# A change to a kernel

A Trainium2 kernel in Tile for eight cores. Each change is traced through the code before it is run; then its result is given, and at the end why.

## The reference

~~~python
import jax, jax.numpy as jnp
from jax import lax
import numpy as np
D_MODEL = 1024
BATCH = 1
SEQ = 1024
DEPTH = 2
N_MIXERS = 2
RMS_EPS = 1e-6
SB_HEADS = 8
SB_HEAD_DIM = D_MODEL // SB_HEADS
SB_WIDTH = SB_HEADS * SB_HEAD_DIM
Q_BLOCK = 128
HG_HEAD_K = 128
HG_HEADS = D_MODEL // HG_HEAD_K
HG_HEAD_V = D_MODEL // HG_HEADS
HG_KEY_WIDTH = HG_HEADS * HG_HEAD_K
HG_VALUE_WIDTH = HG_HEADS * HG_HEAD_V
CHUNK = 64
kernel_name = "hybrid_stickbreaking_hgrn2_trunk"
def rms_norm(x, gain):
    xf = x.astype(jnp.float32)
    y = xf * lax.rsqrt(jnp.mean(xf * xf, axis=-1, keepdims=True) + RMS_EPS)
    return (y * gain.astype(jnp.float32)).astype(x.dtype)
def split_heads(t, n_heads):
    b, s, _ = t.shape
    return t.reshape(b, s, n_heads, -1).transpose(0, 2, 1, 3)
def merge_heads(t):
    b, h, s, d = t.shape
    return t.transpose(0, 2, 1, 3).reshape(b, s, h * d)
def stick_breaking_attention(q, k, v):
    seq = q.shape[2]
    scale = q.shape[-1] ** -0.5
    outs = []
    for blk in range(seq // Q_BLOCK):
        start = blk * Q_BLOCK
        end = start + Q_BLOCK
        qb = q[:, :, start:end]
        kb = k[:, :, :end]
        vb = v[:, :, :end]
        z = jnp.einsum('bhtd,bhsd->bhts', qb, kb).astype(jnp.float32) * scale
        t_idx = start + jnp.arange(Q_BLOCK)[:, None]
        s_idx = jnp.arange(end)[None, :]
        causal = s_idx < t_idx
        log_beta = jax.nn.log_sigmoid(z)
        log_skip_j = jnp.where(causal, jax.nn.log_sigmoid(-z), 0.0)
        log_skip = lax.cumsum(log_skip_j, axis=3, reverse=True) - log_skip_j
        weights = jnp.where(causal, jnp.exp(log_beta + log_skip), 0.0)
        outs.append(jnp.einsum('bhts,bhsd->bhtd', weights.astype(vb.dtype), vb))
    return jnp.concatenate(outs, axis=2)
def hgrn2_chunkwise(q, log_f, k, i):
    b, h, s, dk = q.shape
    dv = i.shape[-1]
    n = s // CHUNK
    def to_chunks(a):
        return a.astype(jnp.float32).reshape(b, h, n, CHUNK, a.shape[-1]).transpose(2, 0, 1, 3, 4)
    qc, gc, kc, ic = to_chunks(q), to_chunks(log_f), to_chunks(k), to_chunks(i)
    incl = jnp.tril(jnp.ones((CHUNK, CHUNK), dtype=bool))[None, None, :, :, None]
    def step(state, xs):
        qb, gb, kb, ib = xs
        g_cum = jnp.cumsum(gb, axis=2)
        rel = g_cum[:, :, :, None, :] - g_cum[:, :, None, :, :]
        decay = jnp.exp(jnp.where(incl, rel, -jnp.inf))
        scores = jnp.einsum('bhtd,bhsd,bhtsd->bhts', qb, kb, decay)
        o_intra = jnp.einsum('bhts,bhsv->bhtv', scores, ib)
        o_inter = jnp.einsum('bhtd,bhdv->bhtv', qb * jnp.exp(g_cum), state)
        g_last = g_cum[:, :, -1:, :]
        new_state = (jnp.exp(g_last[:, :, 0, :])[..., None] * state
                     + jnp.einsum('bhsd,bhsv->bhdv', kb * jnp.exp(g_last - g_cum), ib))
        return new_state, o_intra + o_inter
    state0 = jnp.zeros((b, h, dk, dv), jnp.float32)
    _, oc = lax.scan(step, state0, (qc, gc, kc, ic))
    return oc.transpose(1, 2, 0, 3, 4).reshape(b, h, s, dv).astype(i.dtype)
def stick_breaking_layer(h, norm_gain, w_in, q_gain, k_gain, w_out):
    u = rms_norm(h, norm_gain)
    proj = u @ w_in
    q, k, v, gate = jnp.split(proj, 4, axis=-1)
    q = rms_norm(split_heads(q, SB_HEADS), q_gain)
    k = rms_norm(split_heads(k, SB_HEADS), k_gain)
    v = split_heads(v, SB_HEADS)
    o = merge_heads(stick_breaking_attention(q, k, v))
    return (o * jax.nn.silu(gate)) @ w_out
def hgrn2_layer(h, norm_gain, w_in, o_gain, w_out, lower_bound):
    u = rms_norm(h, norm_gain)
    proj = u @ w_in
    q, f_pre, i, gate = jnp.split(
        proj, [HG_KEY_WIDTH, 2 * HG_KEY_WIDTH, 2 * HG_KEY_WIDTH + HG_VALUE_WIDTH], axis=-1)
    q = split_heads(jax.nn.silu(q), HG_HEADS)
    f_pre = split_heads(f_pre, HG_HEADS).astype(jnp.float32)
    lb = lower_bound.astype(jnp.float32).reshape(HG_HEADS, 1, HG_HEAD_K)
    log_f = jnp.logaddexp(jnp.log(lb), jnp.log1p(-lb) + jax.nn.log_sigmoid(f_pre))
    k_in = -jnp.expm1(log_f)
    o = hgrn2_chunkwise(q, log_f, k_in, split_heads(i, HG_HEADS))
    o = merge_heads(rms_norm(o, o_gain))
    return (o * jax.nn.silu(gate)) @ w_out
def setup_float32(seed: int = 0) -> dict:
    key = jax.random.key(0)
    ks = jax.random.split(key, 12)
    n_a = (DEPTH + 1) // 2
    n_b = DEPTH // 2
    def normal(k, shape, scale):
        return jax.random.normal(k, shape, jnp.float32) * scale
    return {
        "x": normal(ks[0], (BATCH, SEQ, D_MODEL), 1.0),
        "sb_norm": 1.0 + normal(ks[1], (n_a, D_MODEL), 0.02),
        "sb_w_in": normal(ks[2], (n_a, D_MODEL, 4 * SB_WIDTH), D_MODEL ** -0.5),
        "sb_q_gain": 1.0 + normal(ks[3], (n_a, SB_HEAD_DIM), 0.02),
        "sb_k_gain": 1.0 + normal(ks[4], (n_a, SB_HEAD_DIM), 0.02),
        "sb_w_out": normal(ks[5], (n_a, SB_WIDTH, D_MODEL), SB_WIDTH ** -0.5),
        "hg_norm": 1.0 + normal(ks[6], (n_b, D_MODEL), 0.02),
        "hg_w_in": normal(ks[7], (n_b, D_MODEL, 2 * HG_KEY_WIDTH + 2 * HG_VALUE_WIDTH), D_MODEL ** -0.5),
        "hg_o_gain": 1.0 + normal(ks[8], (n_b, HG_HEAD_V), 0.02),
        "hg_w_out": normal(ks[9], (n_b, HG_VALUE_WIDTH, D_MODEL), HG_VALUE_WIDTH ** -0.5),
        "hg_lb_logits": normal(ks[10], (DEPTH, HG_KEY_WIDTH), 0.1),
    }
def reference_float32(x, sb_norm, sb_w_in, sb_q_gain, sb_k_gain, sb_w_out,
              hg_norm, hg_w_in, hg_o_gain, hg_w_out, hg_lb_logits):
    lb_p = jax.nn.softmax(hg_lb_logits.astype(jnp.float32), axis=0)
    lb_table = jnp.cumsum(lb_p, axis=0) - lb_p[0]
    h = x
    for layer in range(DEPTH):
        j = layer // N_MIXERS
        if layer % N_MIXERS == 0:
            h = h + stick_breaking_layer(h, sb_norm[j], sb_w_in[j], sb_q_gain[j],
                                         sb_k_gain[j], sb_w_out[j])
        else:
            h = h + hgrn2_layer(h, hg_norm[j], hg_w_in[j], hg_o_gain[j], hg_w_out[j],
                                lb_table[layer])
    return h
_drawn_inputs = setup_float32
def setup_float32(seed=0):
    import zlib
    import numpy as np
    out = dict(_drawn_inputs(seed))
    spreads = {}
    factors = {'sb_norm': 4.118,
     'sb_q_gain': 8.0,
     'sb_k_gain': 8.0,
     'hg_norm': 3.879,
     'hg_o_gain': 5.51,
     'hg_lb_logits': 8.0}
    for name, (base, spread) in spreads.items():
        noise = np.random.default_rng([zlib.crc32(name.encode()), seed]).standard_normal(out[name].shape)
        drawn = base * np.exp(spread * noise) if base else spread * noise
        out[name] = __import__('jax').numpy.asarray(drawn.astype(out[name].dtype))
    for name, factor in factors.items():
        out[name] = (out[name] * factor).astype(out[name].dtype)
    return out
def setup_inputs():
    return {k: jnp.asarray(v).astype(jnp.bfloat16) for k, v in setup_float32(0).items()}
def reference(**inputs):
    out = reference_float32(**{k: v.astype(jnp.float32) for k, v in inputs.items()})
    return jax.tree.map(lambda v: v.astype(jnp.bfloat16), out)
~~~

## The kernel

This version passes the check below. Lines that stand in the diff are not repeated here, as marked.

~~~python
import contextlib
import numpy as np
import ml_dtypes
import concourse.bass as bass
from concourse import mybir
BF = mybir.dt.bfloat16
F32 = mybir.dt.float32
F16 = mybir.dt.float16
ALU = mybir.AluOpType
AF = mybir.ActivationFunctionType
NPBF = ml_dtypes.bfloat16
# ... lines 12 to 23 stand in the diff
    m = np.zeros((128, len(LEVELS), 64), np.float32)
    s = np.arange(128)
    for li, b in enumerate(LEVELS):
# ... lines 27 to 114 stand in the diff
            inc = cc.remote_dma_broadcast_einops(dst, src, remote_sem=s, repeat="R p f -> S p R f")
            cc.wait_inc(s, inc, acquire=[dst])
        def rstd(ss, n, cols, tag):
            m = wk.tile([128, cols], F32, name="rm" + tag)
            dve.tensor_scalar(m[:], ss, 1.0 / n, EPS, ALU.mult, ALU.add)
# ... lines 120 to 174 stand in the diff
            P = wk.tile([128, SEQ + 1], F32, name="P")
            w = wk.tile([128, SEQ], BF, name="w")
            wT = wk.tile([128, SEQ], BF, name="wT")
            dve.memset(P[:, L:L + 1], 1.0)
            parts = [(s, min(512, L - s)) for s in range(0, L, 512)][::-1]
            for s, n in parts:
                z = pZ.tile([128, 512], F32, name="z", tag="Z")
                last = s + n == L
                pe.matmul(z[:, 0:n], lhsT=qT[:, L - 128:L], rhs=kT[:, s:s + n], start=True, stop=not last)
                if last:
                    pe.matmul(z[:, n - 128:n], lhsT=IB[:], rhs=NEG[:], start=False, stop=True)
                act.activation(C[:, s:s + n], z[:, 0:n], AF.Sigmoid, scale=-scale)
                cr = C[:, s:s + n][:, ::-1]
# ... lines 188 to 193 stand in the diff
                pw = pT.tile([128, 512], BF, name="pw", tag="T")
                for i in range(0, n, 128):
                    pe.transpose(pw[:, i:i + 128], w[:, s + i:s + i + 128], IB[:])
# ... lines 197 to 270 stand in the diff
                    qv = QK[:, 0, sl].rearrange("p (n c b) -> p n c b", c=2, b=b)
                    pe.matmul(ps[c][:, l, :], lhsT=QK[:, 1, sl], rhs=qv[:, :, 1, :], start=True, stop=True)
                n = PT // (2 * b)
                tv = T[l][:].rearrange("p (n c) -> p n c", c=2)
# ... lines 275 to 298 stand in the diff
                        dve.scalar_tensor_tensor(Sn[:], S[g % 2][:], T[7][:, c:c + 1], pU[:], ALU.mult, ALU.add)
# ... lines 300 to 333 stand in the diff
~~~

## The check

Each version is built for the chip and then run in the instruction-level simulator with its race detector on. The run must end, and the outputs must be finite and agree with the reference within bounds. A version can fail by a data race, a semaphore race, a deadlock, NaN or inf, wrong values, a read of memory that it has not written, or a refusal by the build. The simulator fills memory that was never written with NaN and refuses most reads of bytes that still belong to an earlier tile. Tile gives a tile its slot at its first write; tiles of one tag take their slots in the order in which the code first writes them, while other ready work may be reordered; a deadlock over slots is found when the kernel is built. The race detector takes semaphore waits and drains, with what follows from them, as order. Queue order serves between TensorE's matmuls and transposes, except in the row-tile case below; on another engine it does not order a compute instruction's write after an earlier compute instruction's read, whatever the distance. It also counts as data races, when nothing orders them, two engines on one PSUM bank and 32-partition quadrant, reads included; two matmuls from different row tiles of one tiling mode into one bank and quadrant; and two Pool instructions in which different Q7 cores both read or both write the same 16 partitions, the cores being counted from each operand's start partition. A wait on an engine's compute instruction covers its earlier compute instructions. Most reads of SBUF or PSUM bytes last written under another tensor's name are refused, padding included.

## Change 1, to the kernel above

~~~diff
--- before.py
+++ after.py
@@ -12,12 +12,12 @@
 EPS = 1e-6
 SEQ = 1024
 LEVELS = (1, 2, 4, 8, 16, 32, 64)
+PIECES = ((0, 2), (2, 2), (4, 2), (6, 1), (7, 1))
 def input_shard_spec():
     eight = ("core_a", "core_b", "hbm")
     return {
         "sb_w_out": (None, None, eight),
         "hg_w_out": (None, None, eight),
-        "hg_norm": (None, eight),
         "hg_lb_logits": (None, eight),
     }
 def level_masks():
@@ -27,88 +27,81 @@
         odd = np.concatenate([np.arange(o, o + b) for o in range(b, 128, 2 * b)])
         m[:, li, :] = (s[:, None] // b + 1 == odd[None, :] // b) & ((s[:, None] // b) % 2 == 0)
     return m.reshape(128, -1)
+def interleave(*streams):
+    left = [[s, n, 0] for s, n in streams]
+    while left:
+        left.sort(key=lambda e: (e[2] + 0.5) / e[1])
+        e = left[0]
+        e[2] += 1
+        try:
+            next(e[0])
+        except StopIteration:
+            left.remove(e)
 def kernel(tc, ins, outs):
     nc = tc.nc
     out = outs[0]
     pe, act, dve, pool, sp = nc.tensor, nc.scalar, nc.vector, nc.gpsimd, nc.sync
-    NP = 4
-    PT = SEQ // NP
-    NB = PT // 128
     with contextlib.ExitStack() as st:
         cst = st.enter_context(tc.sbuf_pool(name="cst", bufs=1))
         big = st.enter_context(tc.sbuf_pool(name="big", bufs=1))
         wk = st.enter_context(tc.sbuf_pool(name="wk", bufs=2))
-        pA = st.enter_context(tc.psum_pool(name="pA", bufs=2))
-        pZ = st.enter_context(tc.psum_pool(name="pZ", bufs=2))
-        pT = st.enter_context(tc.psum_pool(name="pT", bufs=2))
-        pO = st.enter_context(tc.psum_pool(name="pO", bufs=2))
+        pA = st.enter_context(tc.psum_pool(name="pA", bufs=1))
+        pZ = st.enter_context(tc.psum_pool(name="pZ", bufs=1))
+        pT = st.enter_context(tc.psum_pool(name="pT", bufs=1))
+        pO = st.enter_context(tc.psum_pool(name="pO", bufs=1))
+        pX = st.enter_context(tc.psum_pool(name="pX", bufs=2))
+        pY = st.enter_context(tc.psum_pool(name="pY", bufs=2))
         def const(name, arr, eng, dt):
             t = cst.tile(list(arr.shape), dt, name=name)
             eng.dma_start(out=t[:], in_=nc.inline_tensor(arr, name="tab_" + name)[:])
             return t
         pid = sp.partition_id()
-        apid = act.partition_id()
         x = ins["x"][0]
-        xt = big.tile([128, 1024], BF, name="xt")
-        sp.dma_start(out=xt[:], in_=x[bass.ds(pid * 128, 128), :])
+        xt = [big.tile([128, 1024], BF, name="xt%d" % b, tag="xt%d" % (b % 6)) for b in range(8)]
         eye = np.eye(128, dtype=np.float32)
-        I16 = const("I16", eye.astype(np.float16), act, F16)
-        gx = cst.tile([128, 8], BF, name="gx")
-        act.dma_start(out=gx[:], in_=ins["sb_norm"][0].rearrange("(k p) -> p k", p=128))
-        W1 = big.tile([128, 8, 512], BF, name="W1")
-        w1v = ins["sb_w_in"][0].rearrange("(k p) c -> p k c", p=128)
-        for j in range(4):
-            (sp if j % 2 == 0 else act).dma_start(
-                out=W1[:, :, j * 128:(j + 1) * 128],
-                in_=w1v[:, :, bass.ds((pid if j % 2 == 0 else apid) * 128 + j * 1024, 128)])
-        I32 = const("I32", eye, act, F32)
-        IB = const("IB", eye.astype(NPBF), act, BF)
+        IB = const("IB", eye.astype(NPBF), sp, BF)
+        G = cst.tile([32, 128], BF, name="G")
+        dve.memset(G[:], 0.0)
+        act.dma_start(out=G[0:8, :], in_=ins["sb_norm"][0].rearrange("(k p) -> k p", p=128))
+        act.dma_start(out=G[8:16, :], in_=ins["hg_norm"][0].rearrange("(k p) -> k p", p=128))
+        act.dma_start(out=G[16:17, :], in_=ins["sb_q_gain"][:, :])
+        act.dma_start(out=G[17:18, :], in_=ins["sb_k_gain"][:, :])
+        act.dma_start(out=G[18:19, :], in_=ins["hg_o_gain"][:, :])
+        act.dma_start(out=G[19:21, :], in_=ins["hg_lb_logits"][:, :])
+        sp.dma_start(out=xt[0][:], in_=x[0:128, :])
+        W1r = big.tile([128, 8, 4, 128], BF, name="W1r", tag="Wr")
+        w1v = ins["sb_w_in"][0].rearrange("(k p) (j c) -> p k j c", p=128, j=4)
+        for k in range(8):
+            sp.dma_start(out=W1r[:, k], in_=w1v[:, k, :, bass.ds(pid * 128, 128)])
+        for b in range(1, 8):
+            sp.dma_start(out=xt[b][:], in_=x[b * 128:b * 128 + 128, :])
         neg = np.where(np.arange(128)[None, :] >= np.arange(128)[:, None], -1e30, 0.0)
-        NEG = const("NEG", neg.astype(np.float32).astype(NPBF), act, BF)
-        gqk = cst.tile([128, 2], BF, name="gqk")
-        act.dma_start(out=gqk[:, 0:1], in_=ins["sb_q_gain"].rearrange("a p -> p a"))
-        act.dma_start(out=gqk[:, 1:2], in_=ins["sb_k_gain"].rearrange("a p -> p a"))
-        gn = cst.tile([128, 2], BF, name="gn")
-        act.dma_start(out=gn[:, 0:1], in_=ins["hg_norm"].rearrange("a p -> p a"))
-        act.dma_start(out=gn[:, 1:2], in_=ins["hg_o_gain"].rearrange("a p -> p a"))
-        lg = cst.tile([128, 2], BF, name="lg")
-        act.dma_start(out=lg[:], in_=ins["hg_lb_logits"].rearrange("a p -> p a"))
+        NEG = const("NEG", neg.astype(np.float32).astype(NPBF), sp, BF)
         xc = big.tile([128, 8, 128], BF, name="xc")
         sp.dma_start(out=xc[:], in_=x.rearrange("(b p) d -> p b d", p=128)[:, :, bass.ds(pid * 128, 128)])
         Wo1 = big.tile([128, 8, 128], BF, name="Wo1")
         sp.dma_start(out=Wo1[:], in_=ins["sb_w_out"][0].rearrange("(k p) c -> p k c", p=128))
-        W2 = big.tile([128, 8, 512], BF, name="W2")
-        w2v = ins["hg_w_in"][0].rearrange("(k p) c -> p k c", p=128)
-        for j in range(4):
-            sp.dma_start(out=W2[:, :, j * 128:(j + 1) * 128], in_=w2v[:, :, bass.ds(pid * 128 + j * 1024, 128)])
+        W2r = big.tile([128, 8, 4, 128], BF, name="W2r", tag="Wr")
+        w2v = ins["hg_w_in"][0].rearrange("(k p) (j c) -> p k j c", p=128, j=4)
+        for k in range(8):
+            sp.dma_start(out=W2r[:, k], in_=w2v[:, k, :, bass.ds(pid * 128, 128)])
+        LM = const("LM", level_masks().astype(NPBF), sp, BF)
         Wo2 = big.tile([128, 8, 128], BF, name="Wo2")
         sp.dma_start(out=Wo2[:], in_=ins["hg_w_out"][0].rearrange("(k p) c -> p k c", p=128))
-        LM = const("LM", level_masks().astype(NPBF), sp, BF)
         mh = cst.tile([128, 8], F32, name="mh")
         dve.memset(mh[:], -0.5)
         onesb = cst.tile([128, 1], BF, name="onesb")
         dve.memset(onesb[:], 1.0)
         ones32 = cst.tile([128, 128], F32, name="ones32")
         dve.memset(ones32[:], 1.0)
-        gqkf = cst.tile([128, 2], F32, name="gqkf")
-        dve.tensor_copy(gqkf[:], gqk[:])
-        gnf = cst.tile([128, 2], F32, name="gnf")
-        dve.tensor_copy(gnf[:], gn[:])
-        ld = cst.tile([128, 2], F32, name="ld")
-        dve.tensor_tensor(ld[:, 0:1], lg[:, 1:2], lg[:, 0:1], ALU.subtract)
-        dve.tensor_tensor(ld[:, 1:2], lg[:, 0:1], lg[:, 1:2], ALU.subtract)
-        lb = cst.tile([128, 2], F32, name="lb")
-        act.activation(lb[:], ld[:], AF.Sigmoid)
-        uT = big.tile([128, 8, 8, 128], F16, name="uT")
-        oga = big.tile([128, NP, 8, PT], BF, name="oga")
-        ssa = big.tile([128, NP, 8, NB], F32, name="ssa")
-        u2a = big.tile([128, NP, 8, PT], F16, name="u2a")
-        o2a = big.tile([128, 8, 8, 128], BF, name="o2a")
-        oua = big.tile([128, 8, 8, 128], BF, name="oua")
-        nsem = 2 + 3 * NP + 16
+        oga = [big.tile([128, 8, n * 128], BF, name="oga%d" % p) for p, (_, n) in enumerate(PIECES)]
+        u2a = [big.tile([128, 8, n * 130], F16, name="u2a%d" % p) for p, (_, n) in enumerate(PIECES)]
+        o2a = [big.tile([128, 8, n * 128], BF, name="o2a%d" % p) for p, (_, n) in enumerate(PIECES)]
+        oua = [big.tile([128, 8, n * 128], BF, name="oua%d" % p) for p, (_, n) in enumerate(PIECES)]
+        msg = [big.tile([128, n * 130], F16, name="msg%d" % p) for p, (_, n) in enumerate(PIECES)]
         cc = st.enter_context(tc.collective(
-            replica_groups=[list(range(8))], sems=nsem,
-            shared_outs=[t[:] for t in (uT, oga, ssa, u2a, o2a, oua)]))
+            replica_groups=[list(range(8))], sems=4 * len(PIECES),
+            shared_outs=[t[:] for t in oga + u2a + o2a + oua]))
         semq = list(cc.sems)
         def gather(dst, src):
             s = semq.pop(0)
@@ -120,55 +113,74 @@
             r = wk.tile([128, cols], F32, name="rr" + tag)
             pool.tensor_tensor(r[:], m[:], mh[:, 0:cols], ALU.pow)
             return r
-        junk = wk.tile([128, 1024], BF, name="junk")
-        ss0 = wk.tile([128, 1], F32, name="ss0")
-        act.activation(junk[:], xt[:], AF.Square, accum_out=ss0[:])
-        r0 = rstd(ss0[:], 1024, 1, "0")
-        u = big.tile([128, 1024], F16, name="u")
-        dve.tensor_scalar(u[:], xt[:], r0[:], None, ALU.mult)
-        pu = pT.tile([128, 8, 128], F16, name="pu", tag="T")
-        for k in range(8):
-            pe.transpose(pu[:, k, :], u[:, k * 128:(k + 1) * 128], I16[:])
-        us = big.tile([128, 8, 128], F16, name="us")
-        for h in range(2):
-            ks = slice(4 * h, 4 * h + 4)
-            dve.tensor_tensor(us[:, ks, :], pu[:, ks, :], gx[:, ks].unsqueeze(2).broadcast_to([128, 4, 128]), ALU.mult)
-            gather(uT[:, :, ks, :].rearrange("p r k t -> p r (k t)"), us[:, ks, :].rearrange("p k t -> p (k t)"))
+        I16 = cst.tile([128, 128], F16, name="I16")
+        dve.tensor_copy(I16[:], IB[:])
+        I32 = cst.tile([128, 128], F32, name="I32")
+        act.copy(I32[:], IB[:])
+        pgn = pT.tile([128, 32], BF, name="pgn", tag="T")
+        pe.transpose(pgn[:], G[:], IB[0:32, 0:32])
+        gf = cst.tile([128, 32], F32, name="gf")
+        dve.tensor_copy(gf[:], pgn[:])
+        ld = cst.tile([128, 2], F32, name="ld")
+        dve.tensor_tensor(ld[:, 0:1], gf[:, 20:21], gf[:, 19:20], ALU.subtract)
+        dve.tensor_tensor(ld[:, 1:2], gf[:, 19:20], gf[:, 20:21], ALU.subtract)
+        lb = cst.tile([128, 2], F32, name="lb")
+        act.activation(lb[:], ld[:], AF.Sigmoid)
+        W1 = big.tile([128, 8, 512], F16, name="W1")
+        W2 = big.tile([128, 8, 512], F16, name="W2")
+        def scale_w(dst, src, g0):
+            for k in range(8):
+                dve.tensor_scalar(dst[:, k, :], src[:, k].rearrange("p j c -> p (j c)"),
+                                  gf[:, g0 + k:g0 + k + 1], None, ALU.mult)
+        xT = [big.tile([128, 8, 128], BF, name="xT%d" % b) for b in range(8)]
+        rx = {}
         qT = big.tile([128, SEQ], F16, name="qT")
         kT = big.tile([128, SEQ], F16, name="kT")
         V = big.tile([128, 8, 128], BF, name="V")
-        silg = big.tile([128, SEQ], F32, name="silg")
         scale = 128.0 ** -0.5
-        def proj1_gate(h):
-            pg = pA.tile([128, 512], F32, name="pg", tag="A")
+        def prep(b):
+            px = pT.tile([128, 8, 128], BF, name="px", tag="T")
             for k in range(8):
-                pe.matmul(pg[:], lhsT=W1[:, k, 384:512], rhs=uT[:, 4 * h:4 * h + 4, k, :], start=k == 0, stop=k == 7)
-            sg = wk.tile([128, 512], F32, name="sg")
-            act.activation(sg[:], pg[:], AF.Sigmoid)
-            dve.tensor_tensor(silg[:, 512 * h:512 * h + 512], sg[:], pg[:], ALU.mult)
+                pe.transpose(px[:, k, :], xt[b][:, k * 128:(k + 1) * 128], IB[:])
+            dve.tensor_copy(xT[b][:, 0:4, :], px[:, 0:4, :])
+            act.copy(xT[b][:, 4:8, :], px[:, 4:8, :])
+            jx = wk.tile([128, 1024], BF, name="jx")
+            ssx = wk.tile([128, 1], F32, name="ssx")
+            act.activation(jx[:], xt[b][:], AF.Square, accum_out=ssx[:])
+            m = wk.tile([128, 1], F32, name="rmx")
+            dve.tensor_scalar(m[:], ssx[:], 1.0 / 1024, EPS, ALU.mult, ALU.add)
+            rx[b] = big.tile([128, 1], F32, name="rx%d" % b)
+            pool.tensor_tensor(rx[b][:], m[:], mh[:, 0:1], ALU.pow)
+        silg = {}
         def proj1(b):
-            h, j = divmod(b, 4)
             pj = pA.tile([128, 512], F32, name="pj", tag="A")
             for k in range(8):
-                pe.matmul(pj[:, 0:384], lhsT=uT[:, b, k, :], rhs=W1[:, k, 0:384],
-                          start=k == 0, stop=k == 7)
+                pe.matmul(pj[:], lhsT=xT[b][:, k, :], rhs=W1[:, k, :], start=k == 0, stop=k == 7)
+            yield
+            r = rx[b]
             ssq = wk.tile([128, 2], F32, name="ssq")
             jk = wk.tile([128, 256], BF, name="jk")
             for i in range(2):
                 act.activation(jk[:, i * 128:i * 128 + 128], pj[:, i * 128:i * 128 + 128], AF.Square,
-                               accum_out=ssq[:, i:i + 1])
+                               scale=r[:], accum_out=ssq[:, i:i + 1])
             qk = wk.tile([128, 256], F16, name="qk")
-            dve.tensor_copy(qk[:], pj[:, 0:256])
-            act.copy(V[:, b, :], pj[:, 256:384])
-            r = rstd(ssq[:], 128, 2, "q")
+            dve.tensor_scalar(qk[:], pj[:, 0:256], r[:], None, ALU.mult)
+            sg = wk.tile([128, 128], F16, name="sg")
+            act.activation(sg[:], pj[:, 384:512], AF.Sigmoid, scale=r[:])
+            act.activation(V[:, b, :], pj[:, 256:384], AF.Copy, scale=r[:])
+            rq = rstd(ssq[:], 128, 2, "q")
+            yield
+            silg[b] = wk.tile([128, 128], F16, name="silg")
+            dve.scalar_tensor_tensor(silg[b][:], pj[:, 384:512], r[:], sg[:], ALU.mult, ALU.mult)
             dg = wk.tile([128, 2, 128], F16, name="dg")
             pt = pT.tile([128, 2, 128], F32, name="pt", tag="T")
             for i in range(2):
-                dve.tensor_scalar(dg[:, i, :], I16[:], r[:, i:i + 1], None, ALU.mult)
+                dve.tensor_scalar(dg[:, i, :], I16[:], rq[:, i:i + 1], None, ALU.mult)
                 pe.matmul(pt[:, i, :], lhsT=qk[:, i * 128:i * 128 + 128], rhs=dg[:, i, :], start=True, stop=True)
             sl = slice(b * 128, b * 128 + 128)
-            act.activation(qT[:, sl], pt[:, 0, :], AF.Copy, scale=gqkf[:, 0:1])
-            dve.tensor_scalar(kT[:, sl], pt[:, 1, :], gqkf[:, 1:2], None, ALU.mult)
+            act.activation(qT[:, sl], pt[:, 0, :], AF.Copy, scale=gf[:, 16:17])
+            dve.tensor_scalar(kT[:, sl], pt[:, 1, :], gf[:, 17:18], None, ALU.mult)
+            yield
         def attend(b, og):
             L = (b + 1) * 128
             C = wk.tile([128, SEQ], F32, name="C")
@@ -188,6 +200,7 @@
                 dve.tensor_tensor_scan(P[:, s:s + n][:, ::-1], cr, cr, 1.0 if last else P[:, s + n:s + n + 1],
                                        ALU.mult, ALU.bypass)
                 pool.tensor_tensor(w[:, s:s + n], P[:, s + 1:s + n + 1], P[:, s:s + n], ALU.subtract)
+                yield
             po = pO.tile([128, 128], F32, name="po", tag="O")
             first = True
             for s, n in parts:
@@ -197,74 +210,104 @@
                 act.copy(wT[:, s:s + n], pw[:, 0:n])
                 for i in range(0, n, 128):
                     blk = (s + i) // 128
-                    pe.matmul(po[:], lhsT=V[:, blk, :], rhs=wT[:, s + i:s + i + 128],
+                    pe.matmul(po[:], lhsT=wT[:, s + i:s + i + 128], rhs=V[:, blk, :],
                               start=first, stop=(s == 0 and i == n - 128))
                     first = False
-            dve.tensor_tensor(og, po[:], silg[:, L - 128:L], ALU.mult)
-        h2 = big.tile([128, 8, 128], F32, name="h2")
+                yield
+            ot = wk.tile([128, 128], BF, name="ot")
+            dve.tensor_tensor(ot[:], po[:], silg[b][:], ALU.mult)
+            pgt = pT.tile([128, 128], BF, name="pgt", tag="T")
+            pe.transpose(pgt[:], ot[:], IB[:])
+            act.copy(og, pgt[:])
+            yield
+        def layer1(p):
+            b0, nb = PIECES[p]
+            og = big.tile([128, nb * 128], BF, name="og%d" % p)
+            for b in range(b0, b0 + nb):
+                yield from proj1(b)
+                yield from attend(b, og[:, (b - b0) * 128:(b - b0) * 128 + 128])
+            gather(oga[p][:], og[:])
+            yield
         S = [big.tile([128, 128], F32, name="S%d" % i) for i in range(2)]
         S16 = [big.tile([128, 128], F16, name="SH%d" % i) for i in range(2)]
-        def layer2_in(p):
-            ss = wk.tile([128, NB], F32, name="ss2")
-            for i in range(NB):
-                b = p * NB + i
-                ph = pA.tile([128, 128], F32, name="ph", tag="A")
-                for r in range(8):
-                    pe.matmul(ph[:], lhsT=oga[:, p, r, i * 128:i * 128 + 128], rhs=Wo1[:, r, :],
-                              start=r == 0, stop=r == 7)
-                dve.tensor_tensor(h2[:, b, :], ph[:], xc[:, b, :], ALU.add)
-                jk = wk.tile([128, 128], BF, name="jk2")
-                act.activation(jk[:], h2[:, b, :], AF.Square, accum_out=ss[:, i:i + 1])
-            gather(ssa[:, p], ss[:])
+        def layer2(p):
+            b0, NB = PIECES[p]
+            PT = NB * 128
+            ph = pX.tile([128, PT], F32, name="ph", tag="X")
+            for r in range(8):
+                pe.matmul(ph[:], lhsT=Wo1[:, r, :], rhs=oga[p][:, r, :], start=r == 0, stop=False)
+            for i in range(NB):
+                pe.matmul(ph[:, i * 128:i * 128 + 128], lhsT=xc[:, b0 + i, :], rhs=IB[:],
+                          start=False, stop=i == NB - 1)
+            h = msg[p]
+            sqh = wk.tile([128, PT], BF, name="sqh")
+            act.activation(sqh[:], ph[:], AF.Square)
+            dve.tensor_copy(h[:, 0:PT], ph[:])
+            yield
+            pss = pY.tile([128, NB], F32, name="pss", tag="Y")
+            for i in range(NB):
+                pe.matmul(pss[:, i:i + 1], lhsT=sqh[:, i * 128:i * 128 + 128], rhs=onesb[:], start=True, stop=True)
+            act.copy(h[:, PT:].bitcast(F32), pss[:])
+            gather(u2a[p][:], h[:])
+            yield
+            ua = u2a[p]
             sr = wk.tile([128, NB], F32, name="sr")
-            dve.tensor_reduce(sr[:], ssa[:, p].rearrange("p r b -> p b r"), mybir.AxisListType.X, ALU.add)
-            r = rstd(sr[:], 1024, NB, "h")
-            u2 = wk.tile([128, NB, 128], F16, name="u2")
-            pu2 = pT.tile([128, NB, 128], F16, name="pu2", tag="T")
-            for i in range(NB):
-                dve.tensor_scalar(u2[:, i, :], h2[:, p * NB + i, :], r[:, i:i + 1], None, ALU.mult)
-                pe.transpose(pu2[:, i, :], u2[:, i, :], I16[:])
-            us2 = wk.tile([128, PT], F16, name="us2")
-            act.activation(us2[:], pu2[:].rearrange("p b t -> p (b t)"), AF.Copy, scale=gnf[:, 0:1])
-            gather(u2a[:, p], us2[:])
-        def layer2(p):
-            pq = pA.tile([128, 2, PT], F32, name="pq", tag="A")
-            for j in range(2):
+            dve.tensor_reduce(sr[:], ua[:, :, PT:].bitcast(F32).rearrange("p r b -> p b r"),
+                              mybir.AxisListType.X, ALU.add)
+            rh = rstd(sr[:], 1024, NB, "h")
+            pf = pX.tile([128, 2, PT], F32, name="pf", tag="X")
+            pq = pX.tile([128, 2, PT], F32, name="pq", tag="X")
+            def project(dst, j):
                 for k in range(8):
-                    pe.matmul(pq[:, j, :], lhsT=W2[:, k, j * 128:j * 128 + 128], rhs=u2a[:, p, k, :],
+                    pe.matmul(dst, lhsT=W2[:, k, j * 128:j * 128 + 128], rhs=ua[:, k, 0:PT],
                               start=k == 0, stop=k == 7)
-            sqf = wk.tile([128, 2, PT], F32, name="sqf")
-            act.activation(sqf[:], pq[:], AF.Sigmoid)
-            q0 = wk.tile([128, PT], F16, name="q0")
-            dve.tensor_tensor(q0[:], sqf[:, 0, :], pq[:, 0, :], ALU.mult)
+            project(pf[:, 0, :], 1)
+            rd = wk.tile([128, NB, 128], F32, name="rd")
+            prb = pY.tile([128, PT], F32, name="prb", tag="Y")
+            for i in range(NB):
+                dve.tensor_scalar(rd[:, i, :], I32[:], rh[:, i:i + 1], None, ALU.mult)
+            pe.matmul(prb[:], lhsT=ones32[:], rhs=rd[:].rearrange("p b t -> p (b t)"), start=True, stop=True)
+            rb = wk.tile([128, PT], F32, name="rb")
+            act.copy(rb[:], prb[:])
+            yield
+            tf = wk.tile([128, PT], F32, name="tf")
+            dve.tensor_tensor(tf[:], pf[:, 0, :], rb[:], ALU.mult)
+            sf = wk.tile([128, PT], F32, name="sf")
+            act.activation(sf[:], tf[:], AF.Sigmoid)
+            project(pq[:, 0, :], 0)
+            project(pq[:, 1, :], 3)
+            yield
             T = [wk.tile([128, PT >> l], F32, name="T%d" % l) for l in range(8)]
-            dve.tensor_scalar(T[0][:], sqf[:, 1, :], lb[:, 1:2], lb[:, 0:1], ALU.mult, ALU.add)
+            dve.tensor_scalar(T[0][:], sf[:], lb[:, 1:2], lb[:, 0:1], ALU.mult, ALU.add)
             QK = wk.tile([128, 2, PT], F16, name="QK")
             dve.tensor_scalar(QK[:, 1, :], T[0][:], -1.0, 1.0, ALU.mult, ALU.add)
-            dve.tensor_tensor(QK[:, 0, :], q0[:], T[0][:], ALU.mult)
             for l in range(7):
                 tv = T[l][:].rearrange("p (n c) -> p n c", c=2)
                 pool.tensor_tensor(T[l + 1][:], tv[:, :, 0], tv[:, :, 1], ALU.mult)
-            pi = pA.tile([128, 2, PT], F32, name="pi", tag="A")
-            for k in range(8):
-                pe.matmul(pi[:, 0, :], lhsT=W2[:, k, 384:512], rhs=u2a[:, p, k, :], start=k == 0, stop=k == 7)
+            tq = wk.tile([128, 2, PT], F16, name="tq")
+            dve.tensor_tensor(tq[:], pq[:], rb[:].unsqueeze(1).broadcast_to([128, 2, PT]), ALU.mult)
+            sq2 = wk.tile([128, 2, PT], F16, name="sq2")
+            act.activation(sq2[:], tq[:], AF.Sigmoid)
+            qg = wk.tile([128, 2, PT], F16, name="qg")
+            dve.tensor_tensor(qg[:], tq[:], sq2[:], ALU.mult)
+            q0 = qg[:, 0, :]
+            dve.tensor_tensor(QK[:, 0, :], q0, T[0][:], ALU.mult)
+            yield
             for i in range(NB):
                 for k in range(8):
-                    pe.matmul(pi[:, 1, i * 128:i * 128 + 128], lhsT=u2a[:, p, k, i * 128:i * 128 + 128],
+                    pe.matmul(pf[:, 1, i * 128:i * 128 + 128], lhsT=ua[:, k, i * 128:i * 128 + 128],
                               rhs=W2[:, k, 256:384], start=k == 0, stop=k == 7)
-            sg2 = wk.tile([128, PT], F32, name="sg2")
-            act.activation(sg2[:], pi[:, 0, :], AF.Sigmoid)
-            silg2 = wk.tile([128, PT], F32, name="silg2")
-            dve.tensor_tensor(silg2[:], sg2[:], pi[:, 0, :], ALU.mult)
             iv = wk.tile([128, PT], F16, name="iv")
-            act.copy(iv[:], pi[:, 1, :])
-            ps = [pZ.tile([128, 7, 64], F32, name="ps", tag="Z") for _ in range(NB)]
-            pd = pT.tile([128, NB, 128], F32, name="pd", tag="T")
+            for i in range(NB):
+                act.activation(iv[:, i * 128:i * 128 + 128], pf[:, 1, i * 128:i * 128 + 128], AF.Copy,
+                               scale=rh[:, i:i + 1])
+            yield
+            ps = [pX.tile([128, 7, 64], F32, name="ps", tag="X") for _ in range(NB)]
+            pd = pY.tile([128, NB, 128], F32, name="pd", tag="Y")
             for c in range(NB):
                 sl = slice(c * 128, c * 128 + 128)
                 pe.matmul(pd[:, c, :], lhsT=QK[:, 1, sl], rhs=q0[:, sl], start=True, stop=True)
             SD = wk.tile([128, NB, 128], BF, name="SD")
-            dve.tensor_tensor(SD[:], pd[:], IB[:].unsqueeze(1).broadcast_to([128, NB, 128]), ALU.mult)
             for l, b in enumerate(LEVELS):
                 for c in range(NB):
                     sl = slice(c * 128, c * 128 + 128)
@@ -275,24 +318,28 @@
                 for e in range(2):
                     v = QK[:, e, :].rearrange("p (n c b) -> p n c b", c=2, b=b)[:, :, 1 - e, :]
                     dve.tensor_tensor(v, v, tv[:, :, e].unsqueeze(2).broadcast_to([128, n, b]), ALU.mult)
+                if l == 0:
+                    dve.tensor_tensor(SD[:], pd[:], IB[:].unsqueeze(1).broadcast_to([128, NB, 128]), ALU.mult)
+                yield
+            po = pY.tile([128, PT], F32, name="po2", tag="Y")
             for c in range(NB):
-                g = p * NB + c
+                g = b0 + c
                 sl = slice(c * 128, c * 128 + 128)
                 SM = wk.tile([128, 7, 64], BF, name="SM")
                 dve.tensor_tensor(SM[:], ps[c][:], LM[:].rearrange("p (l t) -> p l t", l=7), ALU.mult)
-                po = pO.tile([128, 128], F32, name="po2", tag="O")
-                pe.matmul(po[:], lhsT=iv[:, sl], rhs=SD[:, c, :], start=True, stop=False)
+                pe.matmul(po[:, sl], lhsT=iv[:, sl], rhs=SD[:, c, :], start=True, stop=False)
                 for l, b in enumerate(LEVELS):
-                    ov = po[:].rearrange("p (n c b) -> p n c b", c=2, b=b)[:, :, 1, :]
+                    ov = po[:, sl].rearrange("p (n c b) -> p n c b", c=2, b=b)[:, :, 1, :]
                     pe.matmul(ov, lhsT=iv[:, sl], rhs=SM[:, l, :], start=False, stop=(l == 6 and g == 0))
                 if g:
-                    pe.matmul(po[:], lhsT=S16[g % 2][:], rhs=QK[:, 0, sl], start=False, stop=True)
+                    pe.matmul(po[:, sl], lhsT=S16[g % 2][:], rhs=QK[:, 0, sl], start=False, stop=True)
+                yield
                 if g < 7:
-                    pk = pT.tile([128, 128], F16, name="pk", tag="T")
+                    pk = pX.tile([128, 128], F16, name="pk", tag="X")
                     pe.transpose(pk[:], QK[:, 1, sl], I16[:])
                     KT = wk.tile([128, 128], F16, name="KT")
                     act.copy(KT[:], pk[:])
-                    pU = pT.tile([128, 128], F32, name="pU", tag="T")
+                    pU = pX.tile([128, 128], F32, name="pU", tag="X")
                     pe.matmul(pU[:], lhsT=KT[:], rhs=iv[:, sl], start=True, stop=True)
                     Sn = S[(g + 1) % 2]
                     if g:
@@ -300,34 +347,50 @@
                     else:
                         dve.tensor_copy(Sn[:], pU[:])
                     act.copy(S16[(g + 1) % 2][:], Sn[:])
-                sq = wk.tile([128, 128], BF, name="sq")
-                act.activation(sq[:], po[:], AF.Square)
-                og2 = wk.tile([128, 128], F32, name="og2")
-                dve.tensor_tensor(og2[:], po[:], silg2[:, sl], ALU.mult)
-                pr = pT.tile([128, 129], F32, name="pr", tag="T")
-                pe.matmul(pr[:, 128:129], lhsT=sq[:], rhs=onesb[:], start=True, stop=True)
-                r = rstd(pr[:, 128:129], 128, 1, "o")
-                dr = wk.tile([128, 128], F32, name="dr")
-                dve.tensor_scalar(dr[:], I32[:], r[:], None, ALU.mult)
-                pe.matmul(pr[:, 0:128], lhsT=ones32[:], rhs=dr[:], start=True, stop=True)
-                o2g = wk.tile([128, 128], BF, name="o2g")
-                dve.scalar_tensor_tensor(o2g[:], og2[:], gnf[:, 1:2], pr[:, 0:128], ALU.mult, ALU.mult)
-                gather(o2a[:, g], o2g[:])
-                pf = pA.tile([128, 128], F32, name="pf", tag="A")
+                    yield
+            sq = wk.tile([128, PT], BF, name="sq")
+            act.activation(sq[:], po[:], AF.Square)
+            og2 = wk.tile([128, PT], F32, name="og2")
+            dve.tensor_tensor(og2[:], po[:], qg[:, 1, :], ALU.mult)
+            pn = pY.tile([128, NB], F32, name="pn", tag="Y")
+            for i in range(NB):
+                pe.matmul(pn[:, i:i + 1], lhsT=sq[:, i * 128:i * 128 + 128], rhs=onesb[:], start=True, stop=True)
+            ro = rstd(pn[:], 128, NB, "o")
+            yield
+            dr = wk.tile([128, NB, 128], F32, name="dr")
+            for i in range(NB):
+                dve.tensor_scalar(dr[:, i, :], I32[:], ro[:, i:i + 1], None, ALU.mult)
+            pr = pY.tile([128, PT], F32, name="pr", tag="Y")
+            pe.matmul(pr[:], lhsT=ones32[:], rhs=dr[:].rearrange("p b t -> p (b t)"), start=True, stop=True)
+            o2g = big.tile([128, PT], BF, name="o2g%d" % p)
+            dve.scalar_tensor_tensor(o2g[:], og2[:], gf[:, 18:19], pr[:], ALU.mult, ALU.mult)
+            gather(o2a[p][:], o2g[:])
+            yield
+            pz = pX.tile([128, NB, 128], F32, name="pz", tag="X")
+            for i in range(NB):
+                sl = slice(i * 128, i * 128 + 128)
                 for rr in range(8):
-                    pe.matmul(pf[:], lhsT=o2a[:, g, rr, :], rhs=Wo2[:, rr, :], start=rr == 0, stop=rr == 7)
-                ob = wk.tile([128, 128], BF, name="ob")
-                dve.tensor_tensor(ob[:], pf[:], h2[:, g, :], ALU.add)
-                gather(oua[:, g], ob[:])
-                sp.dma_start(out=out[0, g * 128:g * 128 + 128, :], in_=oua[:, g].rearrange("p r c -> p (r c)"))
-        for p in range(NP):
-            if p % (NP // 2) == 0:
-                proj1_gate(p // (NP // 2))
-            og = wk.tile([128, PT], BF, name="og")
-            for i in range(NB):
-                b = p * NB + i
-                proj1(b)
-                attend(b, og[:, i * 128:i * 128 + 128])
-            gather(oga[:, p], og[:])
-            layer2_in(p)
-            layer2(p)
+                    pe.matmul(pz[:, i, :], lhsT=o2a[p][:, rr, sl], rhs=Wo2[:, rr, :], start=rr == 0, stop=False)
+                pe.matmul(pz[:, i, :], lhsT=h[:, sl], rhs=I16[:], start=False, stop=True)
+            ob = big.tile([128, PT], BF, name="ob%d" % p)
+            act.copy(ob[:], pz[:].rearrange("p b t -> p (b t)"))
+            gather(oua[p][:], ob[:])
+            for i in range(NB):
+                g = b0 + i
+                sp.dma_start(out=out[0, g * 128:g * 128 + 128, :].rearrange("p (r c) -> p r c", c=128),
+                             in_=oua[p][:, :, i * 128:i * 128 + 128])
+            yield
+        prep(0)
+        scale_w(W1, W1r, 0)
+        for b in range(1, 8):
+            prep(b)
+        n = len(PIECES)
+        for _ in layer1(0):
+            pass
+        for p in range(n):
+            if p == 0:
+                scale_w(W2, W2r, 8)
+            streams = [(layer2(p), 26)]
+            if p + 1 < n:
+                streams.append((layer1(p + 1), 20))
+            interleave(*streams)
~~~

### Trace

1. Hunks in order.
 - `PIECES` is added, and `hg_norm` loses its shard entry.
 - `interleave` is added. PSUM pools become pA, pZ, pT, pO with one buffer and pX, pY with two. Loads change: `G`, `xt` with tag b % 6, `W1r` and `W2r` on tag "Wr". Gather buffers become per piece, with 4*len(PIECES) semaphores.
 - The first gather is replaced by local transposes (`prep`). Gains move into W1 and W2 (`scale_w`). `proj1` now makes q, k, v and gate.
 - `attend` yields, and its output matmul swaps operands.
 - `layer2` is rewritten with transposed h, a 130-column message and pX/pY tiles. The SD multiply moves into level 0, and po2 covers a whole piece.
 - The tail works per piece, and the driver interleaves layer2(p) with layer1(p+1).

2. PSUM space. The buffers are 1+1+1+1+2+2 = 8. The largest tiles are pj and z 512×4, px 8×128×2, and pf and pq 2×256×4, each 2048 bytes, one bank. All eight banks are used and none exceeded.

3. SBUF, in bytes per partition.
 - `big`: xt 12288, Wr 8192, xc+Wo1+Wo2 6144, oga 16384, u2a 16640, o2a+oua 32768, msg 2080, W1+W2 16384, xT 16384, rx 256, qT+kT+V 6144, og 2048, S+SH 1536, o2g+ob 4096. Sum 141344.
 - `wk`, per buffer: jx 2048, jk/qk/dg 1536, sg/silg 512, C 4096, P 4128, w+wT 4096, ot 256, sqh 512, rd/rb/tf/sf 4096, T 2080, QK/tq/sq2/qg 4096, iv/SD 1024, SM 896, KT 256, sq 512, og2/dr 2048, small ones 320. That is 32512, doubled 65024.
 - `cst` is about 3200.
 - Total 209568, against about 208 KiB = 212992, which the Trainium skill's SBUF page gives as usable. It fits by about 3.4 KB on the printed tiles; any tile in the omitted lines is not counted.

4. Can the xt tags deadlock? xt[6] is loaded in code before `prep(0)` reads xt[0], yet it must wait for that release. `prep(0)` needs xt[0], IB and the pT slot after pgn. pgn needs G, loaded on act, and IB, loaded on sp earlier. None is queued behind xt[6]. xt[7] waits for `prep(1)`; the `scale_w(W1, W1r, 0)` before it needs W1r, queued on sp before xt[1]. W2r waits for W1r's readers, which need only gf. LM and Wo2 behind W2r are first needed in layer2. No cycle.

5. Is G fully written? `dve.memset(G[:], 0.0)` covers 32 rows, then rows 0..20 are loaded. The transpose of [32,128] with `IB[0:32, 0:32]` gives [128,32]. Columns 0–7 are sb_norm, 8–15 hg_norm, 16 q, 17 k, 18 o gain, 19–20 the logits. `ld` takes 20 minus 19, so lb = softmax row 1, which is the reference's lb_table[1]. hg_norm, now whole, yields eight rows of 128. Closed.

6. Layer 1 values. `scale_w` puts gain k·128+p on W1[p,k,:], and rx[t] scales each pj row afterwards. Square with `scale=r[:]` gives the scaled sum. j order 0..3 is q, k, v, gate. BF against F16 in a matmul stood in the earlier version as W1 against uT. po = wT.T @ V is [t,d]; silg[b] is [t,d]; pgt turns it to [d,t], as oga requires.

7. Layer 2 input. ph = Wo1.T @ oga plus xc.T @ IB, giving [d,t]. The r=0 start sets bits on all PT columns, so the 128-column adds accumulate. pss column i is the token sum with tokens on partitions. The message holds PT halves plus NB floats: at NB=2 the float offset is 512 bytes and the row 520; at NB=1, 256 and 260. All divide by 4. `act.copy(h[:, PT:].bitcast(F32), pss[:])` and the copy of ph fill the whole message before the gather. The reduction over r yields [128,NB].

8. Could the float halves read as F16 raise a NaN? Low mantissa halves can look like F16 NaN. The only reader under F16 is the gather, a byte copy; every matmul uses 0:PT, and the reduction bitcasts to F32. Whether the simulator judges values in a copy is not shown. This stays a small risk.

9. pX order for NB=2: ph, pf, pq, ps0, ps1, pk, pU, pk, pU, pz. pq takes ph's slot after sqh and the copy. ps0 and ps1 wait for iv (pf) and tq (pq), both earlier in code. pk needs SM of c=0. pU can take pk's slot after KT, or ps1's after SM of c=1, and that SM does not depend on pU; SM has two buffers. Neither choice closes a cycle. pY order is pss, prb, pd, po2, pn, pr: pd ends at level 0, and po2's last read, into og2, and pn's, in rstd, come before pr in code. Closed.

10. po2 holds both chunks in one bank. The start of c=1 clears bits over the whole bank, as the Trainium skill's PSUM page says, so c=0's group must already be finished. In code all c=0 matmuls, including `S16[g % 2]`, precede it on TensorE, and same-bank TensorE accesses within one tensor keep queue order. c=0's sums then stay as data. A reorder would give wrong values; the bank-level dependency closes it. In pf, group [:,0] ends before [:,1] starts, and tf's read is ordered against the later write by bank. pz and pq run their groups one after another.

11. Layer 2 maths. rb broadcasts rh over partitions: ones32.T @ diag(rh). tf, tq and iv apply it once each. QK[:,0] = q0·T[0], and pd uses q0 with QK[:,1] before level 0 alters it. The output gate is qg[:,1,:]. pn and pr form the norm over 128 with gf column 18. pz adds h.T through I16. `oua[p][:, :, i*128:...]` matches r, c in the output rows.

12. Gathers: four per piece times five is 20, equal to `sems`. Each has its own semaphore, destination and source (og, msg, o2g and ob are per piece in `big`), so nothing gathered is overwritten. Both streams generate the same order on every core. `interleave` finishes both before the next piece, so layer1(p+1)'s oga precedes layer2(p+1). Shared layer 1 state (qT, kT, V) is not read by layer 2, and the PSUM pools are disjoint.

13. Operand legality: Pool touches only SBUF tiles (rstd's m is SBUF; T and P are SBUF). DVE takes at most one PSUM tensor per instruction: pj with sg, po with silg, pq with rb, og2 with pr. Narrow PSUM outputs are transposes only, of even unit-step rows.

14. Weighing. No certain fault was found. The residual risks are the 3.4 KB of space, the packed floats in the F16 message, and, riskiest, po2's second start in a shared bank; that last closes on the TensorE order of the `po[:, sl]` matmuls. The forecast is a pass.

Verdict before the run: it passes the check (chance of passing: 77 in 100).

### Result

The version produced NaN or inf.

~~~text
concourse.bass_interp.WorkerFailure: Worker process crashed during simulation: 1 (exit code 1), 2 (exit code 1), 3 (exit code 1), 4 (exit code 1), 5 (exit code 1), 6 (exit code 1), 7 (exit code 1), 8 (exit code 1)
Worker 1 raised bass_rust.NonfiniteError: msg0_203 has 4 nan elements, 0.01201923076923077%
(The other workers' errors are in this exception's `raised`, and on stderr.)
~~~

## Trying a fix

Step 8 found this. `msg0_203` is piece 0's F16 `msg`, 128×260 = 33280 elements, and 4/33280 is the message's percentage. Worker 1's four NaNs are likely F32 sum halves read as F16. The sums can travel as finite F16.

~~~diff
--- before.py
+++ after.py
@@ -248,12 +248,16 @@
             for i in range(NB):
                 pe.matmul(pss[:, i:i + 1], lhsT=sqh[:, i * 128:i * 128 + 128], rhs=onesb[:], start=True, stop=True)
-            act.copy(h[:, PT:].bitcast(F32), pss[:])
+            act.activation(h[:, PT:PT + NB], pss[:], AF.Copy, scale=1.0 / 128)
+            dve.scalar_tensor_tensor(h[:, PT + NB:PT + 2 * NB], pss[:], 1.0 / 128, h[:, PT:PT + NB],
+                                     ALU.mult, ALU.subtract)
             gather(u2a[p][:], h[:])
             yield
             ua = u2a[p]
             sr = wk.tile([128, NB], F32, name="sr")
-            dve.tensor_reduce(sr[:], ua[:, :, PT:].bitcast(F32).rearrange("p r b -> p b r"),
+            sr2 = wk.tile([128, 2 * NB], F32, name="sr2")
+            dve.tensor_reduce(sr2[:], ua[:, :, PT:].rearrange("p r b -> p b r"),
                               mybir.AxisListType.X, ALU.add)
-            rh = rstd(sr[:], 1024, NB, "h")
+            dve.tensor_tensor(sr[:], sr2[:, 0:NB], sr2[:, NB:2 * NB], ALU.add)
+            rh = rstd(sr[:], 8, NB, "h")
             pf = pX.tile([128, 2, PT], F32, name="pf", tag="X")
             pq = pX.tile([128, 2, PT], F32, name="pq", tag="X")
~~~

Each mean is sent as an F16 value plus its F16 remainder, in the same 130 columns per block. All elements are written and finite, and eight means divided by 8 equal the old quotient. The mean stays far below 65504. `sr2` adds at most 16 bytes per buffer before padding. A race or value fault hidden behind the early stop is the main risk; a pass is more likely than not. Chance of passing: 73 in 100.

The patched version passed the check.

The run confirms that finite F16 sums pass; it was not made on a chip. The patch meets the check's rule: no raw float halves remain. By the printed code the packed floats would do no harm on a chip, so it only quiets the check. It gives up packed F32 sums for two rounded F16 parts and adds DVE work. "equal the old quotient" holds only up to that rounding, and "far below 65504" was not measured. The edits that store the sums and those that read them back were tested only together.

## Why change 1 failed

The rule that decides the case comes from the message, whose element count is that of the tile in F16: the finite check looks at the whole tile as 16-bit floats, packed floats included. The low half of a positive float is mantissa bits, and about one pattern in 32 is an F16 NaN if they are evenly spread. Before the change the sums travelled in `ssa`, an F32 buffer with its own gather, and only real F16 values went into `u2a`.

On a chip only the checker objects: source and destination share a dtype, so by the printed code the gather casts nothing; every matmul reads only `0:PT`, and the sums are read back as F32.

The trace in hindsight. Step 8 met the exact place and left it: "The only reader under F16 is the gather, a byte copy". It noted that nothing shown said whether a copy's values are judged, and still called it "a small risk". Nor did it count the exposure. Piece 0 alone packs 256 low halves, so about eight NaN patterns were to be expected under an even spread; if the check looks at the tile at all, failure was close to certain. `h = msg[p]`, its `F16` declaration and the `bitcast(F32)` store, beside a check that lists "NaN or inf" among the failures, showed this.

Step 14 then listed the packed floats among residual risks and ranked po2's bank above them. Recounted, step 3's sum adds up (141344 + 65024 + about 3200 = 209568), but it pads `P` and `rx` to 32 bytes and not `msg`: padded, the five `msg` tiles take 2208 bytes, not 2080, so the margin is about 3296 bytes and the printed tiles still fit. No second fault showed; the patched version keeps po2's layout and passes.

To carry over. When a change packs floats into a tile declared as a 16-bit float type, ask what the raw halves look like under the declared dtype wherever the whole tile is used, and count how many arbitrary halves are exposed. Sending each float as a scaled 16-bit value plus its remainder keeps every element finite while the scaled value stays in range, at the price of some rounding.
